# A change to a kernel

A Trainium2 kernel in raw Bass. Each change is traced through the code before it is run; then its result is given, and at the end why.

## The inputs

From the reference program:

~~~python
D_MODEL = 1024
BATCH = 1
SEQ = 1024
DEPTH = 2
N_MIXERS = 2
N_ATTN_LAYERS = (DEPTH + 1) // 2
N_POOL_LAYERS = DEPTH // 2
N_HEADS = 8
HEAD_DIM = D_MODEL // (2 * N_HEADS)
V_DIM = 2 * HEAD_DIM
QK_WIDTH = 2 * N_HEADS * HEAD_DIM
ROT_DIM = HEAD_DIM // 4
ROPE_THETA = 500000.0
Q_BLOCK = 128
SUBLN_EPS = 1e-5
POOL_WINDOWS = (2, 4, 8, 16)
N_POOL_GROUPS = len(POOL_WINDOWS)
POOL_GROUP_DIM = D_MODEL // N_POOL_GROUPS
N_GROUPS = 4
EXPERTS_PER_GROUP = 8
N_EXPERTS = N_GROUPS * EXPERTS_PER_GROUP
TOP_K = 2
D_EXPERT = D_MODEL // 2
MOE_BLOCK = 128
ROUTER_BIAS_SCALE = 0.01
DEEPNORM_ALPHA = (2 * DEPTH) ** 0.25
DEEPNORM_BETA = (8 * DEPTH) ** -0.25
LN_EPS = 1e-5
CHUNK = 64
EPS = 1e-6
ROPE_THETA_2 = 10000.0
RET_HEADS = 4
RET_HEAD_DIM = 64
RET_WIDTH = RET_HEADS * RET_HEAD_DIM
MLA_HEADS = 8
MLA_NOPE = 64
MLA_ROPE = 32
MLA_V = 64
MLA_WIDTH = MLA_HEADS * MLA_V
MLA_Q_RANK = 256
MLA_KV_RANK = 128
GLA_HEADS = 4
GLA_DK = 32
GLA_DV = 64
GLA_KWIDTH = GLA_HEADS * GLA_DK
def setup_inputs(seed=0):
    out = dict(first_inputs(seed))
    for name, value in second_inputs(seed + 1).items():
        if name != "x":
            out[name + "_2"] = value
    return out
def setup_inputs(seed=0):
    import zlib
    import numpy as np
    out = dict(_drawn_inputs(seed))
    spreads = {}
    factors = {'attn_lk1': 3.566,
     'attn_lq2': 4.2,
     'attn_sub_g': 4.379,
     'pool_scale': 6.112,
     'moe_b_grp_router': 6.973,
     'moe_b_exp_router': 5.045,
     'norm_w_2': 6.9,
     'ada_b_2': 2.87,
     'mla_q_norm_2': 8.0,
     'w_uq_2': 2.723,
     'mla_kv_norm_2': 8.0,
     'gla_b_g2_2': 8.0,
     'gla_norm_2': 8.0,
     'final_norm_2': 2.874}
    for name, (base, spread) in spreads.items():
        noise = np.random.default_rng([zlib.crc32(name.encode()), seed]).standard_normal(out[name].shape)
        drawn = base * np.exp(spread * noise) if base else spread * noise
        out[name] = jnp.asarray(drawn.astype(out[name].dtype))
    for name, factor in factors.items():
        out[name] = (out[name] * factor).astype(out[name].dtype)
    return out
~~~

## The kernel

This version passes the check below. Parts that the changes do not touch are left out, as marked.

~~~python
import math
from contextlib import ExitStack
import numpy as np
# ... lines 4 to 9 stand in the diff
AX = mybir.AxisListType
P = 128
SEQ = 1024
D = 1024
TILES = SEQ // P
KC = D // P
HALF = 512
HEADS = 8
HD = 64
VD = 2 * HD
QKV = 3 * D
ROT = HD // 4
LAMBDA_INIT = 0.8 - 0.6 * math.exp(0.0)
ALPHA = 4 ** 0.25
LN_EPS = 1e-5
RMS_EPS = 1e-6
NEG = -1.0e30
GROUPS, PER_GROUP = 4, 8
EXPERTS = GROUPS * PER_GROUP
DE = D // 2
OVER = 2 * SEQ // P
BLOCKS = EXPERTS + OVER
BCOLS = BLOCKS + 2
POOL_WINDOWS = (2, 4, 8, 16)
PG = D // len(POOL_WINDOWS)
RH, RD = 4, 64
MH, NOPE, ROPE_D, MV = 8, 64, 32, 64
MQ = NOPE + ROPE_D
MQR, MKVR = 256, 128
GH, GDK, GDV, GRANK = 4, 32, 64, 16
CH = 64
COLS = {}
_at = 0
for _n, _w in (("rq", 256), ("rk", 256), ("rv", 256), ("rz", 256), ("mq", 256), ("mkv", 128), ("mkr", 32),
               ("mz", 512), ("gq", 128), ("gk", 128), ("gv", 256), ("gg", 16), ("gz", 256)):
    COLS[_n] = (_at, _at + _w)
    _at += _w
IN_COLS = _at
NCHUNK = 6
CW = IN_COLS // NCHUNK
def constant_parts():
    p = np.arange(P)[:, None]
    c = np.arange(P)[None, :]
    f = np.float32
    parts = {
        "ident": (p == c).astype(f),
# ... lines 56 to 61 left out
    inv = f(500000.0) ** (-np.arange(0, ROT, 2, dtype=f) / f(ROT))
    ang = np.arange(SEQ, dtype=f)[:, None] * inv[None, :].astype(f)
    for name, t in (("rcos", np.cos(ang)), ("rsin", np.sin(ang))):
        parts[name] = t.astype(f).reshape(TILES, P, ROT // 2).transpose(1, 0, 2).reshape(P, -1)
# ... lines 66 to 80 left out
def inverse_counts():
    t = np.arange(SEQ)
    return np.stack([1.0 / np.minimum(t + 1, w) for w in POOL_WINDOWS]).astype(np.float32).reshape(1, -1)
class Phase:
# ... lines 85 to 90 left out
    def sb(self, name, shape, dt=F32):
        return self.stack.enter_context(self.nc.sbuf_tensor(f"{self.name}_{name}", shape, dt))
    def ps(self, name, shape):
        return self.stack.enter_context(self.nc.psum_tensor(f"{self.name}_{name}", shape, F32))
    def sem(self, name):
        s = self.nc.alloc_semaphore(f"{self.name}_{name}")
        self.sems.append(s)
        return s
    def __exit__(self, *exc):
        self.stack.close()
        if exc[0] is None:
            self.nc.clear_and_free_semaphores(self.sems)
            self.nc.all_engine_barrier()
class Chain:
    def __init__(self, eng, sem, base=0):
        self.eng, self.sem, self.base, self.n = eng, sem, base, 0
    def __call__(self, ins):
        self.n += 1
        ins.then_inc(self.sem, 1)
        return ins
    def wait(self):
        self.eng.wait_ge(self.sem, self.base + self.n)
def rows(ap, i):
    return ap[i * P:(i + 1) * P, :] if isinstance(i, int) else ap[bass.ds(i * P, P), :]
def load_columns(eng, w, src, c, width, ready):
    s = slice(c * width, (c + 1) * width)
    eng.dma_start(w[:, :, s], src[:, s].rearrange("(k p) n -> p k n", p=P)).then_inc(ready, 16)
SETTLED = []
def settle(eng):
    eng.sem_inc(SETTLED[-1], 1)
class Angles:
    def __init__(self, ph, K, positions, tabs):
        self.K, self.positions, self.tabs = K, positions, tabs
# ... lines 124 to 128 left out
        self.p_in, self.own, self.r_ready, self.t_ready = (ph.sem(n) for n in ("p_in", "ang_own", "rest_ready", "tabs_ready"))
    def load(self, nc, sp):
        with nc.allow_non_contiguous_dma(reason="1024 positions"):
            sp.dma_start(self.pi[:, :], self.positions.rearrange("o (t p) -> p (o t)", p=P)).then_inc(self.p_in, 16)
    def reduce(self, dve):
# ... lines 134 to 137 left out
        ch = Chain(dve, self.own)
# ... lines 139 to 145 left out
        step(dve.tensor_tensor(ang[:, :, :], pf[:, :].unsqueeze(2).to_broadcast(shape),
                               self.K["inv"].unsqueeze(1).to_broadcast(shape), ALU.mult))
# ... lines 148 to 163 left out
class Modulation:
    def __init__(self, ph, c, ada_w, ada_b, norm_w, mods):
        assert KC == HEADS
        self.c, self.ada_w, self.ada_b, self.norm_w, self.mods = c, ada_w, ada_b, norm_w, mods
        self.cs, self.ck = ph.sb("c", [P, KC]), ph.sb("ck", [P, 2])
        self.w = ph.sb("ada", [P, 2, 3 * D])
        self.acc = ph.sb("ada_sum", [P, 2, 3 * D])
        self.nw = ph.sb("nw", [P, 2, D])
        self.ones = ph.sb("ones", [P, P])
        self.w_in = [ph.sem(f"ada_in{l}") for l in range(2)]
        self.c_in, self.b_in, self.nw_in, self.cleared, self.c_act, self.taken, self.scaled, self.step, self.m_ready, self.m_done = (
            ph.sem(n) for n in ("c_in", "b_in", "nw_in", "cleared", "c_act", "ada_taken", "ada_scaled", "ada_step", "mod_ready", "mod_done"))
    def load_small(self, nc, sp):
# ... lines 177 to 181 left out
        sp.dma_start(self.acc[0:1, :, :], self.ada_b.rearrange("(o l) n -> o l n", o=1)).then_inc(self.b_in, 16)
    def load(self, sp, h):
        for l in range(2):
            sp.wait_ge(self.step, 2 * h + l + 1)
            settle(sp)
            sp.dma_start(self.w[:, l, :], rows(self.ada_w[l], h)).then_inc(self.w_in[l], 16)
    def silu(self, act):
        act.wait_ge(self.c_in, 16)
        act.activation(self.cs[:, :], self.cs[:, :], ACT.Silu).then_inc(self.c_act, 1)
    def clear(self, pool):
        pool.memset(self.acc[:, :, :], 0.0).then_inc(self.cleared, 1)
        pool.memset(self.ones[:, :], 1.0).then_inc(self.cleared, 1)
        pool.sem_inc(self.step, 2)
        pool.wait_ge(self.b_in, 16)
        pool.wait_ge(self.c_act, 1)
    def add(self, pool, h, l):
        pool.tensor_copy(self.ck[:, l:l + 1], self.cs[:, bass.ds(h, 1)] if not isinstance(h, int) else self.cs[:, h:h + 1]).then_inc(self.taken, 1)
        pool.wait_ge(self.taken, 2 * h + l + 1)
        pool.wait_ge(self.w_in[l], 16 * h + 16)
        pool.wait_ge(self.step, 2 * h + l + 1)
        settle(pool)
        pool.tensor_scalar(self.w[:, l, :], self.w[:, l, :], self.ck[:, l:l + 1], None, ALU.mult).then_inc(self.scaled, 1)
        pool.wait_ge(self.scaled, 2 * h + l + 1)
        pool.tensor_tensor(self.acc[:, l, :], self.acc[:, l, :], self.w[:, l, :], ALU.add).then_inc(self.step, 1)
    def total(self, nc, pe, banks):
        pe.wait_ge(self.step, 2 * HEADS + 2)
        pe.wait_ge(self.cleared, 2)
        for l in range(2):
            for n in range(NCHUNK):
                g = NCHUNK * l + n
                if g >= len(banks):
                    pe.wait_ge(self.m_done, g - len(banks) + 1)
                nc.tensor.matmul(banks[g % len(banks)], self.ones[:, :], self.acc[:, l, n * HALF:(n + 1) * HALF],
                                 start=True, stop=True).then_inc(self.m_ready, 1)
    def put(self, dve, banks):
        dve.wait_ge(self.nw_in, 32)
        for l in range(2):
            for n in range(NCHUNK):
                g = NCHUNK * l + n
                part, s = n // 2, slice(n % 2 * HALF, (n % 2 + 1) * HALF)
                dve.wait_ge(self.m_ready, g + 1)
                src = banks[g % len(banks)]
                if part == 1:
                    dve.scalar_tensor_tensor(self.mods[:, l, 0, s], src, 1.0, self.nw[:, l, s], ALU.add, ALU.mult).then_inc(self.m_done, 1)
# ... lines 226 to 267 stand in the diff
            def _(pool):
# ... lines 269 to 324 stand in the diff
    dq = maps * dk
    U = TILES * maps
    groups = [transpose_banks(i + 1) for i in range(TILES)]
    QK_AT = (2, 3, 4, 5)
    G = len(QK_AT) + sum(groups)
    QK_LAST = sum(groups[:QK_AT[-1] + 1]) + len(QK_AT)
    PSLOTS = 4
    diff = maps == 2
    NORM_AT = 3
    def score_banks(u):
        if u // maps < TILES // 2:
            return [u % 4], u - 4 if u >= 4 else u // 2 - 2
        return [2 * (u % 2), 2 * (u % 2) + 1], u - 2 if u - 2 >= U // 2 else U // 2 - 4 + 2 * (u % 2) + 1
    def each_head(eng, body):
        body(0, 0, 0, first=True, last=False)
        with eng.Fori(0, HEADS // 2 - 1) as p:
            body(2 * p + 1, 1, p, first=False, last=False)
            body(2 * p + 2, 0, p + 1, first=False, last=False)
        body(HEADS - 1, 1, HEADS // 2 - 1, first=False, last=True)
    with Phase(nc, name) as ph:
        qs, ks, vs = ph.sb("q", [P, TILES, dq]), ph.sb("k", [P, TILES, dq]), ph.sb("v", [P, 2, TILES, dv])
        qT, kT = ph.sb("qT", [dq, 2, SEQ]), ph.sb("kT", [dq, 2, SEQ])
        prob = ph.sb("prob", [P, PSLOTS, maps, SEQ])
        aT = ph.sb("aT", [P, TILES, P])
        o_sb = ph.sb("o", [P, 2, TILES, dv])
        mx, bias, total, inv = (ph.sb(n, [P, U]) for n in ("mx", "bias", "total", "inv"))
        s_ps = ph.ps("s", [P, 2 * SEQ])
        tp = ph.ps("tp", [P, 2, 4, P])
        o_ps = ph.ps("o_ps", [P, 2, HALF])
        qk_in, tp_ready, tp_copied, s_ready, exp_done, bias_ready, a_ready, o_ready, o_done, own = (
            ph.sem(n) for n in ("qk_in", "tp_ready", "tp_copied", "s_ready", "exp_done", "bias_ready",
                                "a_ready", "o_ready", "o_done", "own"))
        v_in, stored = ([ph.sem(f"{n}{b}") for b in range(2)] for n in ("v_in", "stored"))
        m = Modulation(ph, *modulation) if modulation else None
        if diff:
            lq = ph.sb("lq", [P, 4, HD])
            lt = ph.sb("lt", [P, 2, HD])
            ls = ph.sb("ls", [P, 4])
            lam = ph.sb("lam", [P, 1])
            gsub = ph.sb("gsub", [P, dv])
            sq = ph.sb("sq", [P, TILES, dv])
            ms, rstd, half = (ph.sb(n, [P, TILES]) for n in ("ms", "rstd", "half"))
            l_in, l_sum, l_exp, ms_ready, norm_own, pool_own, normed = (
                ph.sem(n) for n in ("l_in", "l_sum", "l_exp", "ms_ready", "norm_own", "pool_own", "normed"))
        def scores_of(u):
            first_bank = score_banks(u)[0][0]
            return s_ps[:, first_bank * HALF:first_bank * HALF + (u // maps + 1) * P]
        banks = [s_ps[:, n * HALF:(n + 1) * HALF] for n in range(4)]
        with nc.Block() as block:
            @block.sync
            def _(sp):
# ... lines 376 to 380 left out
                def store(h, b):
                    if diff:
                        sp.wait_ge(normed, h + 1)
                    else:
                        sp.wait_ge(o_done, TILES * h + TILES + 2)
                    settle(sp)
                    sp.dma_start(out(h), o_sb[:, b, :, :]).then_inc(stored[b], 16)
                if diff:
                    for n, part in enumerate(lam_parts):
                        sp.dma_start(lq[:, n, :], part.partition_broadcast(P)).then_inc(l_in, 16)
# ... lines 391 to 394 left out
                if m:
                    m.load_small(nc, sp)
                    m.load(sp, 0)
                sp.wait_ge(tp_ready, 4)
                load_qk(1)
                def turn(h, b):
                    sp.wait_ge(tp_ready, 4 + G * h + QK_LAST)
                    load_qk(h + 2)
                    if m:
                        m.load(sp, h + 1)
                    sp.wait_ge(o_ready, TILES * h + TILES)
                    load_v(h + 2, b)
                    store(h, b)
                with sp.Fori(0, HEADS // 2 - 1) as p:
                    for b in range(2):
                        turn(2 * p + b, b)
                if m:
                    m.load(sp, HEADS - 1)
                store(HEADS - 2, 0)
                store(HEADS - 1, 1)
                for b in range(2):
                    sp.wait_ge(stored[b], 16 * (HEADS // 2 + 1))
            @block.tensor
            def _(pe):
                def transpose_qk(at, parity, n):
                    src = (qs, ks)[n // 2]
                    bank_group(at, parity, [src[:, 4 * (n % 2) + t, :] for t in range(4)])
                def bank_group(at, parity, pieces):
                    pe.wait_ge(tp_copied, at + 1)
                    for n, piece in enumerate(pieces):
                        last = nc.tensor.transpose(tp[0:piece.shape[-1], parity, n, :], piece, K["ident"])
                    last.then_inc(tp_ready, 1)
                def scores(h, b, i):
                    n = (i + 1) * P
                    for mp in range(maps):
# ... lines 430 to 432 left out
                        for c in range(0, n, HALF):
                            w = min(HALF, n - c)
# ... lines 435 to 437 left out
                def head(h, b, turn, first, last):
# ... lines 439 to 480 left out
            def _(act):
                if m:
                    m.silu(act)
                for _ in range(2):
                    act.sem_inc(tp_copied, 1)
                    act.sem_inc(exp_done, 1)
# ... lines 487 to 489 left out
                def copy_group(at, parity, dst, n, rows_):
                    act.wait_ge(tp_ready, at + 1)
                    act.copy(dst, tp[0:rows_, parity, 0:n, :]).then_inc(tp_copied, 1)
                def copy_qk(at, parity, b, n):
                    dst = (qT, kT)[n // 2][:, b, n % 2 * HALF:(n % 2 + 1) * HALF]
# ... lines 495 to 502 left out
                def head(h, b, turn, first, last):
# ... lines 504 to 522 left out
            def _(dve):
                dve.sem_inc(o_done, 2)
                for b in range(2):
                    dve.sem_inc(stored[b], 16)
                ch = Chain(dve, own)
                if diff:
# ... lines 529 to 535 left out
                    ch(dve.tensor_tensor(lam[:, :], ls[:, 2:3], ls[:, 3:4], ALU.subtract))
# ... lines 537 to 550 left out
                def combine(ch, h, i):
# ... lines 552 to 555 left out
                    if diff:
# ... lines 557 to 562 left out
                        dve.scalar_tensor_tensor(p0, p0, inv[:, u:u + 1], p1, ALU.mult, ALU.subtract).then_inc(a_ready, 1)
                def evacuate(ch, h, b, turn, i):
                    dve.wait_ge(o_ready, TILES * h + i + 1)
                    if i == 0:
                        dve.wait_ge(stored[b], 16 * turn + 16)
# ... lines 568 to 573 left out
                def norm(h, b):
                    ch = Chain(dve, norm_own, 2 * h)
# ... lines 576 to 578 left out
                    if not (isinstance(h, int) and h == 0):
# ... lines 580 to 588 left out
                def head(h, b, turn, first, last):
                    ch = Chain(dve, own, per_head * h + before)
                    for i in range(TILES):
# ... lines 592 to 601 left out
                        elif not first:
                            evacuate(ch, h - 1, 1 - b, None, TILES - 1)
                        if diff and i == NORM_AT and not first:
# ... lines 605 to 613 left out
            if diff:
                @block.gpsimd
                def _(pool):
# ... lines 617 to 620 left out
                    def head(h, b, turn, first, last):
# ... lines 622 to 624 left out
                        ch = Chain(pool, pool_own, 2 * h + 1)
# ... lines 626 to 629 left out
                        ch(pool.tensor_tensor(o, o, rstd[:, :].unsqueeze(2).to_broadcast([P, TILES, dv]), ALU.mult))
                        ch.wait()
                        pool.tensor_tensor(o, o, gsub[:, :].unsqueeze(1).to_broadcast([P, TILES, dv]), ALU.mult).then_inc(normed, 1)
                    each_head(pool, head)
def with_constants(nc, stack, consts, body):
# ... lines 635 to 637 left out
    K, at = {}, 0
    for name, a in parts.items():
        K[name] = held[:, at:at + a.shape[1]]
        at += a.shape[1]
    SETTLED.append(nc.alloc_semaphore("settled"))
    with Phase(nc, "load") as ph:
        loaded = ph.sem("loaded")
# ... lines 645 to 649 left out
    body(K)
def diff_attention(nc, K, qkv, lam_parts, sub_g, mix, modulation=None):
    def heads(base, width, ap=None):
        return lambda h: (ap if ap is not None else qkv)[:, bass.ds(h * width + base, width)].rearrange("(t p) c -> p t c", p=P)
# ... lines 654 to 668 left out
def phase_out_norm(nc, K, name, mix, w_out, h_in, g, b, w_gr, b_gr, w_er, b_er, h_out, logits, weights=None):
    NL = GROUPS + EXPERTS
    with Phase(nc, name) as ph:
# ... lines 672 to 675 left out
        xin, res, r, hn = (ph.sb(n, [P, D]) for n in ("x", "res", "r", "hn"))
        xT, hT = ph.sb("xT", [P, KC, P]), ph.sb("hT", [P, KC, P])
        stats, mv = ph.sb("stats", [P, 2, 6]), ph.sb("mv", [P, 2])
        rstd, half = ph.sb("rstd", [P, 1]), ph.sb("half", [P, 1])
        tp = ph.ps("tp", [P, 2, 4, P])
        acc = ph.ps("acc", [P, 2, HALF])
        lg = ph.ps("lg", [P, 1, HALF])
        w_in = [ph.sem(f"w_in{c}") for c in range(2)]
        small_in, x_in, res_in, tp_ready, tp_copied, acc_ready, r_ready = (ph.sem(n) for n in (
            "small_in", "x_in", "res_in", "tp_ready", "tp_copied", "acc_ready", "r_ready"))
        ms_ready, rstd_ready, h_ready, lg_ready, lg_done, stored, own = (ph.sem(n) for n in (
            "ms_ready", "rstd_ready", "h_ready", "lg_ready", "lg_done", "stored", "own"))
        with nc.Block() as block:
            @block.sync
            def _(sp):
                sp.dma_start(xin[:, :], mix[0:P, :]).then_inc(x_in, 16)
# ... lines 692 to 694 left out
                for n, row in enumerate((g, b)):
                    sp.dma_start(gb[:, n, :], row.partition_broadcast(P)).then_inc(small_in, 16)
# ... lines 697 to 700 left out
                def turn(i, transposed):
                    sp.wait_ge(tp_ready, transposed)
                    sp.dma_start(xin[:, :], rows(mix, i + 1)).then_inc(x_in, 16)
                    sp.wait_ge(r_ready, 2 * i + 4)
                    sp.dma_start(res[:, :], rows(h_in, i + 1)).then_inc(res_in, 16)
                    sp.wait_ge(h_ready, i + 1)
                    sp.dma_start(rows(h_out, i), hn[:, :]).then_inc(stored, 16)
# ... lines 708 to 714 left out
                sp.dma_start(rows(h_out, TILES - 1), hn[:, :]).then_inc(stored, 16)
                sp.wait_ge(stored, 16 * (TILES + 1))
            @block.tensor
            def _(pe):
                def transposes(src, n):
                    for bnk in range(2):
                        pe.wait_ge(tp_copied, 2 * n + bnk + 1)
                        for k in range(4):
                            last = nc.tensor.transpose(tp[:, bnk, k, :], src[:, (4 * bnk + k) * P:(4 * bnk + k + 1) * P], K["ident"])
                        last.then_inc(tp_ready, 1)
                def product(i, c):
                    pe.wait_ge(w_in[c], 16)
# ... lines 727 to 730 left out
                    last.then_inc(acc_ready, 1)
# ... lines 732 to 737 left out
                def tile(i, last=False):
# ... lines 739 to 743 left out
                    if not last:
                        pe.wait_ge(x_in, 16 * i + 32)
                        transposes(xin, 2 * i + 1)
                    route(i - 1, 4 * i + 4)
                pe.wait_ge(x_in, 16)
# ... lines 749 to 752 left out
                pe.wait_ge(x_in, 32)
# ... lines 754 to 762 left out
            def _(act):
                act.sem_inc(tp_copied, 1)
                act.sem_inc(tp_copied, 1)
                def copies(dst, n):
                    for bnk in range(2):
                        act.wait_ge(tp_ready, 2 * n + bnk + 1)
                        act.copy(dst[:, 4 * bnk:4 * bnk + 4, :], tp[:, bnk, :, :]).then_inc(tp_copied, 1)
# ... lines 770 to 777 left out
            def _(dve):
                dve.sem_inc(r_ready, 1)
                dve.sem_inc(r_ready, 1)
                dve.sem_inc(lg_done, 1)
                dve.sem_inc(stored, 16)
                def norm(i, ch):
                    dve.wait_ge(res_in, 16 * i + 16)
                    for c in range(2):
                        s = slice(c * HALF, (c + 1) * HALF)
                        dve.wait_ge(acc_ready, 2 * i + c + 1)
                        dve.scalar_tensor_tensor(r[:, s], res[:, s], ALPHA, acc[:, c, :], ALU.mult, ALU.add).then_inc(r_ready, 1)
                    dve.wait_ge(r_ready, 2 * i + 4)
                    layer_norm_steps(dve, ch, r, stats, mv, ms_ready)
                    dve.wait_ge(stored, 16 * i + 16)
                    if not isinstance(i, int):
                        dve.wait_ge(tp_ready, 4 * i + 2)
                    affine(dve, ch, r, mv, gb, rstd, rstd_ready, i, hn, h_ready)
                def put_logits(i):
                    dve.wait_ge(lg_ready, i + 1)
                    dve.tensor_tensor(logits[:, bass.ds(i, 1), :], lg[:, 0:1, 0:NL], br[:, :].unsqueeze(1), ALU.add).then_inc(lg_done, 1)
# ... lines 798 to 810 left out
def phase_route(nc, K, name, logits, gates, dest_i, tok_i, blk_i, pairs_i):
    T = TILES
    NL = GROUPS + EXPERTS
    with Phase(nc, name) as ph:
# ... lines 815 to 824 left out
        cnt, nov, cum, ob, obe, zero = (t2(n, EXPERTS) for n in ("cnt", "nov", "cum", "ob", "obe", "zero"))
# ... lines 826 to 836 left out
        own, m_ready, ranked, exp_in, exp_out, ab_ready, tok_ready = (ph.sem(n) for n in (
            "own", "m_ready", "ranked", "exp_in", "exp_out", "ab_ready", "tok_ready"))
        with nc.Block() as block:
# ... lines 840 to 848 left out
                nc.tensor.matmul(pr[:, :, :], K["before"], M[:, :, :], start=True, stop=False)
# ... lines 850 to 858 left out
            def _(dve):
# ... lines 860 to 884 left out
                dve.tensor_tensor(ge[:, :, :], gl, wide(gmax[:, :], GROUPS), ALU.subtract).then_inc(exp_in, 1)
# ... lines 886 to 898 left out
                dve.tensor_tensor(ex[:, :], v2[:, :], v1[:, :], ALU.subtract).then_inc(exp_in, 1)
# ... lines 900 to 943 left out
                dve.sem_inc(ab_ready, 1)
# ... lines 945 to 961 left out
class ExpertWeights(Phase):
# ... lines 963 to 965 left out
    def __enter__(self):
# ... lines 967 to 969 left out
        self.gu_in, self.d_in = ([self.sem(f"{n}{u}") for u in range(2)] for n in ("gu_in", "d_in"))
        return self
    def load_gate_up(self, sp, e, u):
        for src, dst in zip(self.sources[0], (self.wg, self.wu)):
            sp.dma_start(dst[:, u, :, :], src[bass.ds(e, 1), :, :].rearrange("o (k p) n -> p (o k) n", p=P)).then_inc(self.gu_in[u], 16)
    def load_down(self, sp, e, u):
        sp.dma_start(self.wd[:, u, :, :], self.sources[1][bass.ds(e, 1), :, :].rearrange("o (k p) n -> p (o k) n", p=P)).then_inc(self.d_in[u], 16)
# ... lines 977 to 982 left out
def phase_experts(nc, K, name, h, weights, tok_i, blk_i, pairs_i, y):
    FC = DE // P
    with Phase(nc, name) as ph:
# ... lines 986 to 988 left out
        xT = ph.sb("xT", [P, KC, P])
# ... lines 990 to 992 left out
        tp = ph.ps("tp", [P, 2, 4, P])
# ... lines 994 to 996 left out
        x_in, idx_ready, tp_ready, xT_ready, g_ready, gu_ready, silu_done, h_ready, hp_ready, hT_ready = (
            ph.sem(n) for n in ("x_in", "idx_ready", "tp_ready", "xT_ready", "g_ready", "gu_ready", "silu_done",
                                "h_ready", "hp_ready", "hT_ready"))
        y_ready, y_done = ph.sem("y_ready"), ph.sem("y_done")
        stored = [ph.sem(f"stored{u}") for u in range(2)]
        def pairs(eng):
            return eng.value_load(pairs_i[0:1, 0:1], min_val=EXPERTS // 2, max_val=BLOCKS // 2)
        with nc.Block() as block:
# ... lines 1005 to 1016 left out
            def _(pool):
                n = pairs(pool)
                def gather(b, u):
                    pool.tensor_copy(idx[:, u, :], tok_i[:, bass.ds(b, 1)] if not isinstance(b, int) else tok_i[:, b:b + 1]).then_inc(idx_ready, 1)
                    pool.wait_ge(idx_ready, b + 1)
                    settle(pool)
                    pool.indirect_dma_start(out=xg[:, u, :], out_offset=None, in_=h,
                                            in_offset=bass.IndirectOffsetOnAxis(ap=idx[:, u, :], axis=0)).then_inc(x_in, 16)
                gather(0, 0)
                with pool.Fori(0, n) as p:
                    for u in range(2):
                        b = 2 * p + u
                        pool.wait_ge(tp_ready, 2 * b + 2)
                        gather(b + 1, 1 - u)
                pool.wait_ge(x_in, n * 32 + 16)
                settle(pool)
            @block.tensor
            def _(pe):
                n = pairs(pe)
                def transposes(b, u):
                    pe.wait_ge(x_in, 16 * b + 16)
                    for bnk in range(2):
                        for k in range(4):
                            last = nc.tensor.transpose(tp[:, bnk, k, :], xg[:, u, (4 * bnk + k) * P:(4 * bnk + k + 1) * P], K["ident"])
                        last.then_inc(tp_ready, 1)
                for _ in range(2):
                    pe.sem_inc(gu_ready, 1)
                    pe.sem_inc(y_ready, 2)
                transposes(0, 0)
                with pe.Fori(0, n) as p:
                    for u in range(2):
                        b = 2 * p + u
                        pe.wait_ge(gu_in[u], 32 * p + 32)
                        pe.wait_ge(xT_ready, 2 * b + 2)
# ... lines 1051 to 1060 left out
                            last = nc.tensor.transpose(hp[:, k, :], hh[:, k * P:(k + 1) * P], K["ident"])
# ... lines 1062 to 1071 left out
            def _(act):
                n = pairs(act)
                for u in range(2):
                    act.sem_inc(stored[u], 16)
                def copies(b):
                    for bnk in range(2):
                        act.wait_ge(tp_ready, 2 * b + bnk + 1)
                        act.copy(xT[:, 4 * bnk:4 * bnk + 4, :], tp[:, bnk, :, :]).then_inc(xT_ready, 1)
                copies(0)
                with act.Fori(0, n) as p:
                    for u in range(2):
# ... lines 1083 to 1088 left out
                        act.dma_start(y[bass.ds(b * P, P), :], ysb[:, u, :]).then_inc(stored[u], 16)
                for u in range(2):
                    act.wait_ge(stored[u], n * 16 + 16)
                    settle(act)
            @block.vector
            def _(dve):
                n = pairs(dve)
                dve.sem_inc(h_ready, 1)
                dve.sem_inc(y_done, 2)
                with dve.Fori(0, n) as p:
                    for u in range(2):
# ... lines 1100 to 1105 left out
                        dve.wait_ge(stored[u], 16 * p + 16)
                        for c in range(2):
                            dve.wait_ge(y_ready, 2 * b + c + 5)
                            dve.tensor_copy(ysb[:, u, c * HALF:(c + 1) * HALF], yp[:, c, :]).then_inc(y_done, 1)
def phase_combine(nc, K, name, h, y, gates, dest_i, g, b, out):
    with Phase(nc, name) as ph:
# ... lines 1112 to 1117 left out
        small_in, idx_ready, scaled, used, ms_ready, rstd_ready, h_ready, own = (
            ph.sem(n) for n in ("small_in", "idx_ready", "scaled", "used", "ms_ready", "rstd_ready", "h_ready", "own"))
        h_in, y_in, stored = ([ph.sem(f"{n}{u}") for u in range(2)] for n in ("h_in", "y_in", "stored"))
        PAIRS = TILES // 2
        with nc.Block() as block:
            @block.sync
            def _(sp):
                def load(i, u):
                    sp.dma_start(hin[:, u, :], rows(h, i)).then_inc(h_in[u], 16)
                def store(i, u):
                    sp.wait_ge(h_ready, i + 3)
                    sp.dma_start(rows(out, i), hn[:, u, :]).then_inc(stored[u], 16)
                load(0, 0)
                load(1, 1)
                for n, row in enumerate((g, b)):
                    sp.dma_start(gb[:, n, :], row.partition_broadcast(P)).then_inc(small_in, 16)
# ... lines 1134 to 1141 left out
                for u in range(2):
                    sp.wait_ge(stored[u], 16 * (PAIRS + 1))
            @block.gpsimd
            def _(pool):
                pool.memset(half[:, :], -0.5).then_inc(rstd_ready, 1)
                pool.wait_ge(rstd_ready, 1)
                def gather(i, u):
                    col = slice(i, i + 1) if isinstance(i, int) else bass.ds(i, 1)
                    pool.tensor_copy(idx[:, u, :, :], dest_i[:, :, col]).then_inc(idx_ready, 1)
                    pool.wait_ge(idx_ready, i + 1)
                    settle(pool)
                    for c in range(2):
                        pool.indirect_dma_start(out=yin[:, u, c, :], out_offset=None, in_=y,
                                                in_offset=bass.IndirectOffsetOnAxis(ap=idx[:, u, c, :], axis=0)).then_inc(y_in[u], 16)
# ... lines 1156 to 1177 left out
            def _(dve):
                dve.wait_ge(small_in, 32)
                dve.sem_inc(h_ready, 2)
                for u in range(2):
                    dve.sem_inc(stored[u], 16)
                with dve.Fori(0, PAIRS) as p:
                    for u in range(2):
# ... lines 1185 to 1194 left out
                        dve.wait_ge(stored[u], 16 * p + 16)
                        affine(dve, ch, r[:, u], mv[:, u], gb, rstd[:, u], rstd_ready, i, hn[:, u], h_ready)
def phase_pool(nc, K, h, w_in, w_grp, ls, counts, mix):
# ... lines 1198 to 1200 left out
    with Phase(nc, "pool") as ph:
# ... lines 1202 to 1204 left out
        xin = ph.sb("x", [P, D])
# ... lines 1206 to 1211 left out
        tp = ph.ps("tp", [P, 2, 4, P])
        up = ph.ps("up", [P, 2, HALF])
        yp = ph.ps("yp", [P, 2, HALF])
        w_in_s, small_in, x_in, tp_ready, tp_copied, u_ready, u_copied, p_ready, y_ready, y_done, stored, own, padded = (
            ph.sem(n) for n in ("w_in", "small_in", "x_in", "tp_ready", "tp_copied", "u_ready", "u_copied", "p_ready",
                                "y_ready", "y_done", "stored", "own", "padded"))
        with nc.Block() as block:
            @block.sync
            def _(sp):
                sp.dma_start(xin[:, :], h[0:P, :]).then_inc(x_in, 16)
                for k in range(KC):
                    sp.dma_start(w[:, k, :], w_in[k * P:(k + 1) * P, :]).then_inc(w_in_s, 16)
# ... lines 1224 to 1227 left out
                with sp.Fori(0, TILES - 1) as i:
                    sp.wait_ge(tp_ready, 2 * i + 2)
                    sp.dma_start(xin[:, :], rows(h, i + 1)).then_inc(x_in, 16)
                for g in range(NG):
                    sp.wait_ge(y_done, 2 + TILES // 2 * (g + 1))
                    sp.dma_start(mix[:, g * PG:(g + 1) * PG].rearrange("(t p) c -> p t c", p=P), ysb[:, :, :]).then_inc(stored, 16)
                sp.wait_ge(stored, 16 * NG)
            @block.tensor
            def _(pe):
                with pe.Fori(0, TILES) as i:
                    pe.wait_ge(x_in, 16 * i + 16)
                    for b in range(2):
                        pe.wait_ge(tp_copied, 2 * i + b + 1)
                        for k in range(4):
                            last = nc.tensor.transpose(tp[:, b, k, :], xin[:, (4 * b + k) * P:(4 * b + k + 1) * P], K["ident"])
                        last.then_inc(tp_ready, 1)
                pe.wait_ge(w_in_s, 16 * KC)
# ... lines 1245 to 1272 left out
            def _(act):
                act.sem_inc(tp_copied, 2)
                act.sem_inc(u_copied, 2)
# ... lines 1276 to 1287 left out
            def _(dve):
# ... lines 1289 to 1294 left out
                def window(ct):
                    g = ct // CG
                    dve.wait_ge(u_copied, 2 * ct + 4)
                    src, step, n = u[:, :], 1, 0
                    while step < POOL_WINDOWS[g]:
                        ch(dve.tensor_tensor(s[:, n % 2, PADW:], src[:, PADW:], src[:, PADW - step:PADW + SEQ - step], ALU.add))
                        ch.wait()
                        src, step, n = s[:, n % 2, :], 2 * step, n + 1
# ... lines 1303 to 1323 left out
def phase_project(nc, K, name, x, w_in, q_norm, w_uq, kv_norm, w_ukv, mod, tabs, proj, mq, mk, mkv):
    AB = 3
    with Phase(nc, name) as ph:
# ... lines 1327 to 1329 left out
        xin, h = ph.sb("x", [P, D]), ph.sb("h", [P, D])
        ss, rstd, half = ph.sb("ss", [P, 2]), ph.sb("rstd", [P, 1]), ph.sb("half", [P, 2])
        hT = ph.sb("hT", [P, KC, P])
        row = ph.sb("row", [P, IN_COLS])
        t1 = ph.sb("t1", [P, 4, 8, 32])
# ... lines 1335 to 1339 left out
        tp = ph.ps("tp", [P, 2, 4, P])
        acc = ph.ps("acc", [P, AB, HALF])
# ... lines 1342 to 1350 left out
        col = {n: row[:, a:b] for n, (a, b) in COLS.items()}
        with nc.Block() as block:
            @block.sync
            def _(sp):
# ... lines 1355 to 1361 left out
                def load(i):
# ... lines 1363 to 1414 left out
                def transposes(i):
                    pe.wait_ge(h_ready, i + 1)
                    for b in range(2):
                        pe.wait_ge(tp_copied, 2 * i + b + 1)
                        for k in range(4):
                            last = nc.tensor.transpose(tp[:, b, k, :], h[:, (4 * b + k) * P:(4 * b + k + 1) * P], K["ident"])
                        last.then_inc(tp_ready, 1)
# ... lines 1422 to 1432 left out
                        last = nc.tensor.transpose(lt[:, k, :], lat[:, k * P:(k + 1) * P], K["ident"])
# ... lines 1434 to 1518 left out
            def _(dve):
# ... lines 1520 to 1534 left out
                def first_part(i, base):
# ... lines 1536 to 1538 left out
                    cos, sin = angles(i, 2 * RH, 1)
                    rotate(ch, g[:, :, 0:32], g[:, :, 32:64], g[:, :, 0:32], g[:, :, 32:64], cos, sin, [rt[:, n] for n in range(4)])
                    kr = col["mkr"].unsqueeze(1)
                    cos, sin = angles(i, 1, 2)
# ... lines 1543 to 1562 left out
                def second_part(i, base):
                    ch = Chain(dve, own, base)
                    dve.wait_ge(lp_copied, 4 * i + 6)
                    cos, sin = angles(i, MH, 2)
# ... lines 1567 to 1588 left out
def phase_mix_out(nc, K, name, proj, mla_o, x, w_g2, b_g2, gla_norm, w_out, mod, final_norm, out):
    final = final_norm is not None
    with Phase(nc, name) as ph:
# ... lines 1592 to 1595 left out
        row = ph.sb("row", [P, IN_COLS])
# ... lines 1597 to 1623 left out
        u0, u1, op, acc = (ph.ps(n, [P, HALF]) for n in ("u0", "u1", "op", "acc"))
# ... lines 1625 to 1630 left out
        col = {n: row[:, a:b] for n, (a, b) in COLS.items()}
        scale_g = GDK ** -0.5
        with nc.Block() as block:
            @block.sync
            def _(sp):
# ... lines 1636 to 1642 left out
                def store(i):
                    sp.wait_ge(S["xn_ready"], i + 1)
                    sp.dma_start(rows(out, i), xn[:, :]).then_inc(S["stored"], 16)
# ... lines 1646 to 1827 left out
                act.sem_inc(S["stored"], 16)
# ... lines 1829 to 1960 left out
def program(nc, A, consts, out):
    def scratch(name, *shape):
        return nc.dram_tensor(f"scratch_{name}", shape, F32, kind="Internal").ap()
    qkv, mix, y = scratch("qkv", SEQ, QKV), scratch("mix", SEQ, D), scratch("y", BLOCKS * P, D)
# ... lines 1965 to 1967 left out
    with ExitStack() as stack:
# ... lines 1969 to 1983 left out
        def body(K):
            x = A["x"][0]
            phase_qkv(nc, K, x, A["attn_w_qkv"][0], qkv, y, A["positions_2"], tabs)
            diff_attention(nc, K, qkv, [A[f"attn_{n}"] for n in ("lq1", "lk1", "lq2", "lk2")], A["attn_sub_g"], mix,
                           (A["c_2"], A["ada_w_2"], A["ada_b_2"], A["norm_w_2"], mods))
            moe_layer(K, 0, A["attn_w_o"][0], x, h[0], h[1])
            phase_pool(nc, K, h[1], A["pool_w_in"][0], A["pool_w_grp"][0], A["pool_scale"], A["inverse_counts"], mix)
            moe_layer(K, 1, A["pool_w_out"][0], h[1], h[2], h[3])
            src = h[3]
            for l in range(2):
                r = slice(l, l + 1)
                mod = mods[:, l]
                phase_project(nc, K, f"project{l}", src, A["w_in_2"][l], A["mla_q_norm_2"][r, :], A["w_uq_2"][l],
                              A["mla_kv_norm_2"][r, :], A["w_ukv_2"][l], mod, tabs, proj, mq, mk, mkv)
                mla_attention(nc, K, f"mla{l}", mq, mk, mkv, mla_o)
                phase_mix_out(nc, K, f"mixout{l}", proj, mla_o, src, A["gla_w_g2_2"][l], A["gla_b_g2_2"][r, :],
                              A["gla_norm_2"][r, :], A["w_out_2"][l], mod,
                              A["final_norm_2"].rearrange("(a n) -> a n", a=1) if l == 1 else None, out[0] if l == 1 else x1)
                src = x1
# ... lines 2003 to 2026 left out
~~~

## The check

Each version is built for the chip and then run in the instruction-level simulator with its race detector on. The run must end, and the outputs must be finite and agree with the reference within bounds. A version can fail by a data race, a semaphore race, a deadlock, NaN or inf, wrong values, a read of memory that it has not written, or a refusal by the build. The simulator fills memory that was never written with NaN and refuses most reads of bytes that still belong to an earlier tile.

## Change 1, to the kernel above

~~~diff
--- before.py
+++ after.py
@@ -4,6 +4,7 @@
 import concourse.bass as bass
 from concourse import mybir
 F32 = mybir.dt.float32
+F32R = mybir.dt.float32r
 I32 = mybir.dt.int32
 ALU = mybir.AluOpType
 ACT = mybir.ActivationFunctionType
@@ -226,42 +227,80 @@
                 else:
                     dve.tensor_copy(self.mods[:, l, 1 if part == 0 else 2, s], src).then_inc(self.m_done, 1)
         dve.wait_ge(self.m_done, 2 * NCHUNK)
+def part_hi(act, hi, src):
+    return act.copy(hi, src)
+def part_lo(dve, lo, src, hi):
+    return dve.tensor_tensor(lo, src, hi.bitcast(F32), ALU.subtract)
+def split_product(nc, acc, a, b):
+    n = len(a[0])
+    for k in range(n):
+        nc.tensor.matmul(acc, a[0][k], b[0][k], start=(k == 0), stop=False)
+        nc.tensor.matmul(acc, a[0][k], b[1][k], start=False, stop=False)
+        last = nc.tensor.matmul(acc, a[1][k], b[0][k], start=False, stop=(k == n - 1))
+    return last
 def phase_qkv(nc, K, x, w_qkv, qkv, y=None, positions=None, tabs=None):
+    ORDER = [4, 0, 1, 2, 3, 5]
+    SLOTS = 4
+    HH = HALF // HD
     with Phase(nc, "qkv") as ph:
-        w = ph.sb("w", [P, KC, QKV])
-        xin = ph.sb("x", [P, D])
-        xT = ph.sb("xT", [P, KC, P])
-        row = ph.sb("row", [P, QKV])
-        t1 = ph.sb("t1", [P, 4, 32, ROT // 2])
+        raw = ph.sb("raw", [P, KC, HALF])
+        wh, wl = ph.sb("wh", [P, 2, KC, HALF], F32R), ph.sb("wl", [P, 2, KC, HALF], F32R)
+        xh, xl = ph.sb("xh", [P, KC, SEQ], F32R), ph.sb("xl", [P, KC, SEQ], F32R)
+        xin = ph.sb("x", [P, 2, D])
+        row = ph.sb("row", [P, SLOTS, HALF])
+        t1 = ph.sb("t1", [P, 4, HH, ROT // 2])
+        zero = ph.sb("zero", [P, D])
         tp = ph.ps("tp", [P, 2, 4, P])
-        acc = ph.ps("acc", [P, NCHUNK, HALF])
-        w_in = [ph.sem(f"w_in{c}") for c in range(NCHUNK)]
-        x_in, tp_ready, xT_ready = (ph.sem(n) for n in ("x_in", "tp_ready", "xT_ready"))
-        acc_ready, row_ready, stored, rope = (ph.sem(n) for n in ("acc_ready", "row_ready", "stored", "rope"))
-        rot_done, zero_set, zeroed = ph.sem("rot_done"), ph.sem("zero_set"), ph.sem("zeroed")
-        zero = ph.sb("zero", [P, D])
+        acc = ph.ps("acc", [P, SLOTS, HALF])
+        raw_in, tp_ready, x_hi, x_lo, w_hi, w_lo, acc_ready, acc_done, rope, row_done, zero_set, zeroed = (
+            ph.sem(n) for n in ("raw_in", "tp_ready", "x_hi", "x_lo", "w_hi", "w_lo", "acc_ready", "acc_done",
+                                "rope", "row_done", "zero_set", "zeroed"))
+        x_in = [ph.sem(f"x_in{u}") for u in range(2)]
+        stored = [ph.sem(f"stored{u}") for u in range(SLOTS)]
         angles = Angles(ph, K, positions, tabs) if tabs is not None else None
+        def each_chunk(eng, body):
+            body(0, 0)
+            with eng.Fori(0, 2) as p:
+                body(2 * p + 1, 1)
+                body(2 * p + 2, 0)
+            body(NCHUNK - 1, 1)
+        def columns(s):
+            return ORDER[s] * HALF if isinstance(s, int) else (s - 1) * HALF
         with nc.Block() as block:
             @block.sync
             def _(sp):
-                sp.dma_start(xin[:, :], x[0:P, :]).then_inc(x_in, 16)
-                for c in range(NCHUNK):
-                    load_columns(sp, w, w_qkv, c, HALF, w_in[c])
+                def load_raw(s, col):
+                    if s is not None:
+                        sp.wait_ge(w_lo, KC * s + KC)
+                        settle(sp)
+                    sp.dma_start(raw[:, :, :], w_qkv[:, bass.ds(col, HALF)].rearrange("(k p) n -> p k n", p=P)).then_inc(raw_in, 16)
+                def load_x(i):
+                    sp.dma_start(xin[:, i % 2, :], rows(x, i)).then_inc(x_in[i % 2], 16)
+                load_x(0)
+                load_raw(None, columns(0))
+                load_x(1)
                 if angles:
                     angles.load(nc, sp)
+                load_raw(0, columns(1))
+                for i in range(2, TILES):
+                    sp.wait_ge(tp_ready, 2 * (i - 2) + 2)
+                    load_x(i)
                 sp.wait_ge(zero_set, 1)
                 if y is not None:
                     for b in range(EXPERTS, BLOCKS):
                         sp.dma_start(y[b * P:(b + 1) * P, :], zero[:, :]).then_inc(zeroed, 16)
-                def store(i):
-                    sp.wait_ge(rot_done, i + 1)
-                    sp.dma_start(rows(qkv, i), row[:, :]).then_inc(stored, 16)
-                with sp.Fori(0, TILES - 1) as i:
-                    sp.wait_ge(tp_ready, 2 * i + 2)
-                    sp.dma_start(xin[:, :], rows(x, i + 1)).then_inc(x_in, 16)
-                    store(i)
-                store(TILES - 1)
-                sp.wait_ge(stored, 16 * (TILES + 1))
+                def chunk(s, u, load=True):
+                    if load:
+                        load_raw(s + 1, columns(s + 2))
+                    for t in range(TILES):
+                        sp.wait_ge(row_done, TILES * s + t + 1)
+                        settle(sp)
+                        sp.dma_start(qkv[t * P:(t + 1) * P, bass.ds(columns(s), HALF)], row[:, t % SLOTS, :]).then_inc(stored[t % SLOTS], 16)
+                with_load = NCHUNK - 2
+                for s in range(NCHUNK):
+                    chunk(s, s % 2, load=s < with_load)
+                for u in range(SLOTS):
+                    sp.wait_ge(stored[u], 16 * (NCHUNK * TILES // SLOTS + 1))
                 if y is not None:
                     sp.wait_ge(zeroed, 16 * OVER)
             @block.gpsimd
@@ -269,56 +308,97 @@
                 pool.memset(zero[:, :], 0.0).then_inc(zero_set, 1)
             @block.tensor
             def _(pe):
-                with pe.Fori(0, TILES) as i:
-                    pe.wait_ge(x_in, 16 * i + 16)
+                def transposes(i):
+                    pe.wait_ge(x_in[i % 2], 16 * (i // 2) + 16)
                     for b in range(2):
+                        pe.wait_ge(x_lo, 2 * i + b + 1)
                         for k in range(4):
-                            last = nc.tensor.transpose(tp[:, b, k, :], xin[:, (4 * b + k) * P:(4 * b + k + 1) * P],
-                                                       K["ident"])
+                            last = nc.tensor.transpose(tp[:, b, k, :], xin[:, i % 2, (4 * b + k) * P:(4 * b + k + 1) * P], K["ident"])
                         last.then_inc(tp_ready, 1)
-                    pe.wait_ge(xT_ready, 2 * i + 2)
-                    for c in range(NCHUNK):
-                        pe.wait_ge(w_in[c], 16)
-                        pe.wait_ge(row_ready, NCHUNK * i + c + 1)
-                        for k in range(KC):
-                            last = nc.tensor.matmul(acc[:, c, :], xT[:, k, :], w[:, k, c * HALF:(c + 1) * HALF],
-                                                    start=(k == 0), stop=(k == KC - 1))
-                        last.then_inc(acc_ready, 1)
+                def chunk(s, u):
+                    pe.wait_ge(w_lo, KC * s + KC)
+                    for t in range(TILES):
+                        if isinstance(s, int) and s == 0:
+                            if t + 1 < TILES:
+                                transposes(t + 1)
+                            pe.wait_ge(x_lo, 2 * t + 4)
+                        pe.wait_ge(acc_done, TILES * s + t + 1)
+                        cols = slice(t * P, (t + 1) * P)
+                        split_product(nc, acc[:, t % SLOTS, :], [[p_[:, k, cols] for k in range(KC)] for p_ in (xh, xl)],
+                                      [[p_[:, u, k, :] for k in range(KC)] for p_ in (wh, wl)]).then_inc(acc_ready, 1)
+                transposes(0)
+                each_chunk(pe, chunk)
             @block.scalar
             def _(act):
-                for _ in range(NCHUNK):
-                    act.sem_inc(row_ready, 1)
-                act.sem_inc(stored, 16)
-                with act.Fori(0, TILES) as i:
+                act.sem_inc(acc_done, SLOTS)
+                for u in range(SLOTS):
+                    act.sem_inc(stored[u], 16)
+                def x_his(i):
                     for b in range(2):
                         act.wait_ge(tp_ready, 2 * i + b + 1)
-                        act.copy(xT[:, 4 * b:4 * b + 4, :], tp[:, b, :, :]).then_inc(xT_ready, 1)
-                    for c in range(NCHUNK):
-                        act.wait_ge(acc_ready, NCHUNK * i + c + 1)
-                        if c == 0:
-                            act.wait_ge(stored, 16 * i + 16)
-                        act.copy(row[:, c * HALF:(c + 1) * HALF], acc[:, c, :]).then_inc(row_ready, 1)
+                        part_hi(act, xh[:, 4 * b:4 * b + 4, i * P:(i + 1) * P], tp[:, b, :, :]).then_inc(x_hi, 1)
+                def w_his(s, u, k):
+                    act.wait_ge(raw_in, 16 * s + 16)
+                    part_hi(act, wh[:, u, k, :], raw[:, k, :]).then_inc(w_hi, 1)
+                def chunk(s, u):
+                    first = isinstance(s, int) and s == 0
+                    for t in range(TILES):
+                        if first and t + 1 < TILES:
+                            x_his(t + 1)
+                        act.wait_ge(acc_ready, TILES * s + t + 1)
+                        act.wait_ge(stored[t % SLOTS], 16 * (TILES // SLOTS * s + t // SLOTS) + 16)
+                        act.copy(row[:, t % SLOTS, :], acc[:, t % SLOTS, :]).then_inc(acc_done, 1)
+                        if not (isinstance(s, int) and s == NCHUNK - 1):
+                            w_his(s + 1, 1 - u, t)
+                x_his(0)
+                for k in range(KC):
+                    w_his(0, 0, k)
+                each_chunk(act, chunk)
                 if angles:
                     angles.sines(act)
             @block.vector
             def _(dve):
-                g = row[:, 0:2 * D].rearrange("p (h d) -> p h d", d=HD)
-                r1, r2 = g[:, :, 0:ROT // 2], g[:, :, ROT // 2:ROT]
+                dve.sem_inc(x_lo, 2)
                 if angles:
                     angles.reduce(dve)
-                with dve.Fori(0, TILES) as i:
-                    ch = Chain(dve, rope, 5 * i)
-                    cos = K["rcos"].rearrange("p (t c) -> p t c", t=TILES)[:, bass.ds(i, 1), :].to_broadcast([P, 32, ROT // 2])
-                    sin = K["rsin"].rearrange("p (t c) -> p t c", t=TILES)[:, bass.ds(i, 1), :].to_broadcast([P, 32, ROT // 2])
-                    dve.wait_ge(row_ready, NCHUNK * (i + 1) + 4)
-                    ch(dve.tensor_tensor(t1[:, 0], r1, cos, ALU.mult))
-                    ch(dve.tensor_tensor(t1[:, 1], r2, sin, ALU.mult))
-                    ch(dve.tensor_tensor(t1[:, 2], r1, sin, ALU.mult))
-                    ch(dve.tensor_tensor(t1[:, 3], r2, cos, ALU.mult))
-                    ch.wait()
-                    ch(dve.tensor_tensor(r1, t1[:, 0], t1[:, 1], ALU.subtract))
-                    dve.wait_ge(row_ready, NCHUNK * (i + 2))
-                    dve.tensor_tensor(r2, t1[:, 2], t1[:, 3], ALU.add).then_inc(rot_done, 1)
+                def x_los(i):
+                    for b in range(2):
+                        dve.wait_ge(x_hi, 2 * i + b + 1)
+                        part = (slice(None), slice(4 * b, 4 * b + 4), slice(i * P, (i + 1) * P))
+                        part_lo(dve, xl[part], tp[:, b, :, :], xh[part]).then_inc(x_lo, 1)
+                def w_los(s, u, k):
+                    dve.wait_ge(w_hi, KC * s + k + 1)
+                    part_lo(dve, wl[:, u, k, :], raw[:, k, :], wh[:, u, k, :]).then_inc(w_lo, 1)
+                def chunk(s, u):
+                    rotated = not (isinstance(s, int) and s in (0, NCHUNK - 1))
+                    for t in range(TILES):
+                        if isinstance(s, int) and s == 0 and t + 1 < TILES:
+                            x_los(t + 1)
+                        dve.wait_ge(acc_done, TILES * s + t + 1 + SLOTS)
+                        if rotated:
+                            ch = Chain(dve, rope, 5 * (TILES * (s - 1) + t))
+                            g = row[:, t % SLOTS, :].rearrange("p (h d) -> p h d", d=HD)
+                            r1, r2 = g[:, :, 0:ROT // 2], g[:, :, ROT // 2:ROT]
+                            cos, sin = (K[n].rearrange("p (t c) -> p t c", t=TILES)[:, t:t + 1, :].to_broadcast([P, HH, ROT // 2])
+                                        for n in ("rcos", "rsin"))
+                            if t:
+                                ch.wait()
+                            ch(dve.tensor_tensor(t1[:, 0], r1, cos, ALU.mult))
+                            ch(dve.tensor_tensor(t1[:, 1], r2, sin, ALU.mult))
+                            ch(dve.tensor_tensor(t1[:, 2], r1, sin, ALU.mult))
+                            ch(dve.tensor_tensor(t1[:, 3], r2, cos, ALU.mult))
+                            ch.wait()
+                            ch(dve.tensor_tensor(r1, t1[:, 0], t1[:, 1], ALU.subtract))
+                            dve.tensor_tensor(r2, t1[:, 2], t1[:, 3], ALU.add).then_inc(row_done, 1)
+                            dve.wait_ge(row_done, TILES * s + t + 1)
+                        else:
+                            dve.sem_inc(row_done, 1)
+                        if not (isinstance(s, int) and s == NCHUNK - 1):
+                            w_los(s + 1, 1 - u, t)
+                x_los(0)
+                for k in range(KC):
+                    w_los(0, 0, k)
+                each_chunk(dve, chunk)
 def transpose_banks(n):
     return (n + 3) // 4
 def phase_attention(nc, K, name, q, k, v, out, maps, dk, dv, mask, scale, lam_parts=None, sub_g=None, modulation=None):
~~~

### Trace

1. The diff, hunk by hunk.
- Hunk 1 adds `F32R`.
- Hunk 2 adds `part_hi`, `part_lo` and `split_product` (three matmuls per k), and rewrites the buffers of `phase_qkv`: `raw`, `wh`/`wl`, `xh`/`xl`, two-slot `xin`, four-slot `row`, smaller `t1`, `zero`; PSUM `tp` and four-bank `acc`; semaphores `raw_in`, `x_hi`, `x_lo`, `w_hi`, `w_lo`, `acc_done`, `row_done`, `x_in[2]`, `stored[4]`. The sync queue now loads weights chunk by chunk and stores each row tile of each chunk.
- Hunk 3 rewrites the tensor, scalar and vector blocks: the work is chunk-outer (6), tile-inner (8), with weights for chunk s+1 split one k per tile.

2. Column order. `ORDER = [4, 0, 1, 2, 3, 5]`; a symbolic s gives `(s - 1) * HALF`. For s=1 this is 0 and ORDER[1]=0; s=4 gives 3 and ORDER[4]=3. Sync uses only integers. Loads: columns(0), columns(1), then `load_raw(s + 1, columns(s + 2))` for s=0..3, reaching columns(5). All six chunks are loaded once, and rotation applies to s=1..4, columns 0 to 2047, the q and k part. Indices agree.

3. PSUM and operands. `tp` takes 2*4*128*4 = 4 KiB, 2 banks; `acc` 4 banks; 6 of 8. `part_hi` is a ScalarE copy from PSUM or SBUF; `part_lo` is a VectorE subtract with at most one PSUM input (`tp`), the other in SBUF. Each accumulation group owns its bank, and only k=0's first matmul has `start=True`, as the Trainium skill's PSUM page requires of a group. How the builder treats F32R output is not decided by a printed line; both writers declare that dtype and the transposes still take fp32 inputs.

4. SBUF. raw 16, wh 32, wl 32, xh 32, xl 32, xin 8, row 8, t1 1, zero 4 KiB: 165 KiB, against about 124 KiB before. The persistent tensors and `Angles` are partly left out, so no total can be formed; `mods` (24 KiB) and the tables sit beside it. No refusal follows from the printed lines.

5. Start-up. Sync: x0, raw chunk 0, x1, then `load_raw(0, columns(1))` waits w_lo >= 8. PE `transposes(0)` waits x_lo >= 1 and 2; `dve.sem_inc(x_lo, 2)` covers them. ScalarE does x_his(0), then w_his(0,0,k) on raw_in >= 16; VectorE does x_los(0) (x_lo = 4) and eight w_los, so w_lo = 8. Sync moves on, and raw receives chunk 1 after its last reader. Is `tp` overwritten early? `transposes(1)` bank 0 waits x_lo >= 3, which is x_los(0) b=0, itself behind x_hi; both readers are done.

6. The x loads. `load_x(i)` waits tp_ready >= 2*(i-2)+2: load_x(2) needs 2, load_x(7) needs 12, that is transposes 0 to 5. PE issues transposes(5) at t=4 of chunk 0, behind x_lo >= 12 (2 + x_los 0..4 = 12); x_los(4) is at VectorE's t=3. Nothing there depends on a store: ScalarE's tiles 0..3 use the initial stored = 16, and w_his(1,1,0..3) use raw_in >= 32, already loaded. Sync therefore gets past load_x(7), `zero_set` and the zero stores.

7. Sync chunk 0. The first thing `chunk(0, 0)` does, since s=0 < 4, is `load_raw(1, columns(2))`, with `sp.wait_ge(w_lo, KC * s + KC)` at s=1: w_lo >= 16. The eight stores of chunk 0 come after it on the same queue. Can w_lo reach 16 with no store issued?

8. Tracing w_lo. It stands at 8 after start-up. VectorE adds one per tile through `w_los(s + 1, 1 - u, t)`, each waiting w_hi >= 8*1 + t + 1, incremented by ScalarE's `w_his(1, 1, t)`, which follows the copy of tile t.
- t=0..3: ScalarE waits stored[t] >= 16*(0+0)+16 = 16, met by the initial increment. acc_done goes to 8, w_hi to 12, row_done to 4, w_lo to 12.
- t=4: ScalarE does x_his(5), sees acc_ready >= 5, then `act.wait_ge(stored[t % SLOTS], 16 * (TILES // SLOTS * s + t // SLOTS) + 16)` = stored[0] >= 16*(0+1)+16 = 32.

9. Who raises stored[0] from 16 to 32? Only the sync store of tile 0, `.then_inc(stored[t % SLOTS], 16)`, queued behind the w_lo >= 16 wait. ScalarE stops at t=4 before its copy, so w_his(1,1,4) is never issued, w_hi stays 12, VectorE stops at acc_done >= 9 (value 8), and w_lo stays 12. Sync needs 16 and ScalarE needs sync. The cycle closes whatever the timing, because both waits are in program order and no other queue increments `stored`, `w_hi` or `w_lo`.

10. Could the four missing increments come from elsewhere? `w_lo` is incremented only in `w_los`, whose k in the prologue runs 0..7 for s=0 only. The extra increments on `stored` are one of 16 per slot. No escape.

11. Remaining places. raw reuse is behind w_lo, so both its readers are done. Slot 1-u of wh is rewritten after acc_ready for the current chunk, and the skill's TensorE page says matmuls complete in program order, so the previous chunk's reads are over. The rope chain: base 5*(8(s-1)+t); `if t: ch.wait()` orders the prior tile's fifth step, and `row_done` is waited on afterwards. raw_in has one load in flight at a time. No race shows before the stop.

12. Weighing. The circular wait in chunk 0 between sync's w_lo >= 16 and ScalarE's stored[0] >= 32 is met on every schedule; a refusal over space or F32R is only a possibility. The forecast is a hang in the first phase.

Verdict before the run: it deadlocks (chance of passing: 3 in 100).

### Result

The version deadlocked.

~~~text
DeadlockException: Deadlock detected!
simulate(): machine quiescent with 25 timeline(s) still parked — deadlock:
  core 0 I-119: parked on SemWait { wait: SyncWait { sync_type: semaphore, id: 106, ant_name: Some("qkv_w_lo"), wait_mode: sem_ge_imm, wait_value: Some(16), wait_reg: None }, receive_overhead_ns: 0 }
  core 0 I-1302: parked on SemWait { wait: SyncWait { sync_type: semaphore, id: 115, ant_name: Some("qkv_stored0"), wait_mode: sem_ge_imm, wait_value: Some(32), wait_reg: None }, receive_overhead_ns: 8 }
  core 0 I-1628: parked on SemWait { wait: SyncWait { sync_type: semaphore, id: 108, ant_name: Some("qkv_acc_done"), wait_mode: sem_ge_imm, wait_value: Some(9), wait_reg: None }, receive_overhead_ns: 11 }
  core 0 I-2036: parked on SemWait { wait: SyncWait { sync_type: semaphore, id: 96, ant_name: Some("barrier_Pool_Activation_PE_DVE_SP_gather"), wait_mode: sem_ge_imm, wait_value: Some(4), wait_reg: None }, receive_overhead_ns: 8 }
  core 0 I-520: parked on SemWait { wait: SyncWait { sync_type: semaphore, id: 104, ant_name: Some("qkv_x_lo"), wait_mode: sem_ge_imm, wait_value: Some(15), wait_reg: None }, receive_overhead_ns: 29 }
[cut]
~~~

## Trying a fix

Steps 7 to 9 found this fault. The message's `qkv_w_lo` wait for 16 is the sync queue's, `qkv_stored0` for 32 is ScalarE's at tile 4, and `qkv_acc_done` for 9 is VectorE's. The load must follow the chunk's stores, whose `row_done` waits do not need it.

~~~diff
--- before.py
+++ after.py
@@ -291,10 +291,10 @@
                         sp.dma_start(y[b * P:(b + 1) * P, :], zero[:, :]).then_inc(zeroed, 16)
                 def chunk(s, u, load=True):
-                    if load:
-                        load_raw(s + 1, columns(s + 2))
                     for t in range(TILES):
                         sp.wait_ge(row_done, TILES * s + t + 1)
                         settle(sp)
                         sp.dma_start(qkv[t * P:(t + 1) * P, bass.ds(columns(s), HALF)], row[:, t % SLOTS, :]).then_inc(stored[t % SLOTS], 16)
+                    if load:
+                        load_raw(s + 1, columns(s + 2))
                 with_load = NCHUNK - 2
                 for s in range(NCHUNK):
~~~

Stores 0 to 3 now raise all four `stored` semaphores to 32, so tiles 4 to 7 finish and `w_lo` reaches 16, which the load waits for. Chunk s needs only the weights of chunk s+1 in `raw`, loaded at start-up or after chunk s-1's stores. Load count and space are unchanged. Reuse of `raw`, `row` and the weight slots recounts cleanly; a race or a numerical fault that the stop hid remains the risk. Chance of passing: 80 in 100.

The patched version passed the check.

The run confirms the cause and the patch cures the fault; the patched version was not run on a chip. The move is small and gives up nothing that the change set out to do. The try said that the load must follow the chunk's stores; by the printed waits it needs to follow only stores 0 to 3, because tiles 4 to 7 wait for no later store of their chunk. `w_los(s + 1, 1 - u, 7)` follows `row_done` of tile 7, so the load's own `w_lo` wait already came after all eight `row_done` counts. The run shows no race or numerical fault behind the stop.

## Why change 1 failed

The deciding rule comes from the code: each queue meets its waits in program order, and the increments that these two waits need have no other source. Before the change all weight chunks were loaded ahead of the loop with no wait, and the wait for tile i's `tp_ready` depended only on stores issued earlier. The Trainium skill's page on debugging hangs names unsatisfiable semaphore waits as a cause, so a chip would likely hang too (not run).

The trace in hindsight. The forecast was right, and steps 7 to 9 decided it. The trace did not follow PE to its stop: at t=6, `transposes(7)` waits for 15 on `x_lo`, which stands at 14 after `x_los(5)`, a consequence of VectorE stopping. The doubts in steps 3 and 4 over F32R and space rested partly on left-out lines. The result settles that the build did not refuse this version, since simulation started. Step 11 claimed only that no race shows before the stop; the pass of the patched version, which keeps every line apart from the moved load, fits that, in the simulator only.

To carry over. When a queue that stores ring slots also prefetches, run its waits in order: check that the count the prefetch needs can be reached with only the slots that are free at first or freed by stores queued ahead of it (here, in chunk 0, four slots for eight tiles), without the stores queued behind it.
